# A change to a kernel

A Trainium2 kernel in Tile. Each change is traced through the code before it is run; then its result is given, and at the end why.

## The inputs

From the reference program:

~~~python
D_MODEL = 1024
BATCH = 1
SEQ = 1024
DEPTH = 1
D_MIX = D_MODEL
HEAD_DIM = 64
N_Q_HEADS = (D_MIX // 2) // HEAD_DIM
N_KV_HEADS = 2
Q_PER_KV = N_Q_HEADS // N_KV_HEADS
D_ATTN = N_Q_HEADS * HEAD_DIM
D_KV = N_KV_HEADS * HEAD_DIM
WINDOW = 128
ATTN_BLOCK = 128
ROPE_THETA = 10000.0
D_S5 = D_MIX // 4
S5_GROUP = 16
S5_GROUPS = D_S5 // S5_GROUP
S5_STATE = 64
D_LRU = D_MIX - D_ATTN - D_S5
LRU_HEADS = 4
LRU_HEAD_DIM = D_LRU // LRU_HEADS
LRU_CONV = 4
LRU_C = 8.0
D_IN = D_ATTN + 2 * D_KV + D_S5 + 2 * D_LRU
SPLITS = (D_ATTN, D_ATTN + D_KV, D_ATTN + 2 * D_KV, D_ATTN + 2 * D_KV + D_S5, D_ATTN + 2 * D_KV + D_S5 + D_LRU)
D_FF = ((8 * D_MODEL // 3 + 127) // 128) * 128
FFN_CONV = 3
ALPHA = (2 * DEPTH) ** 0.25
BETA = (8 * DEPTH) ** -0.25
LN_EPS = 1e-5
RMS_EPS = 1e-6
kernel_name = 'hymba_swa_s5_rglru_deepnorm_trunk'
_first_inputs = setup_inputs
_narrow_inputs = setup_inputs
~~~

The reference program's inputs, by name, type and shape:

~~~text
x: float32 [1, 1024, 1024]
w_in: float32 [1, 1024, 1536]
b_in: float32 [1, 1536]
attn_sinks: float32 [1, 8]
s5_a_re: float32 [1, 16, 64]
s5_a_im: float32 [1, 16, 64]
s5_b_re: float32 [1, 16, 64, 16]
s5_b_im: float32 [1, 16, 64, 16]
s5_c_re: float32 [1, 16, 16, 64]
s5_c_im: float32 [1, 16, 16, 64]
s5_d: float32 [1, 256]
s5_log_dt: float32 [1, 16]
s5_glu_w: float32 [1, 256, 256]
s5_glu_b: float32 [1, 256]
lru_conv_w: float32 [1, 4, 256]
lru_conv_b: float32 [1, 256]
lru_wx: float32 [1, 4, 64, 64]
lru_bx: float32 [1, 256]
lru_wa: float32 [1, 4, 64, 64]
lru_ba: float32 [1, 256]
lru_a_param: float32 [1, 256]
mix_norm_g: float32 [1, 1024]
w_out: float32 [1, 1024, 1024]
b_out: float32 [1, 1024]
ln1_g: float32 [1, 1024]
ln1_b: float32 [1, 1024]
ffn_w_gate: float32 [1, 1024, 2816]
ffn_w_up: float32 [1, 1024, 2816]
ffn_conv_w: float32 [1, 3, 2816]
ffn_conv_b: float32 [1, 2816]
ffn_w_down: float32 [1, 2816, 1024]
ln2_g: float32 [1, 1024]
ln2_b: float32 [1, 1024]
~~~

## The kernel

This version passes the check below. Parts that the changes do not touch are left out, as marked.

~~~python
import itertools
import math
from contextlib import contextmanager
from contextlib import ExitStack
import concourse.bass as bass
import concourse.tile as tile
from concourse import mybir
from concourse._compat import with_exitstack
F32 = mybir.dt.float32
F32R = mybir.dt.float32r
I32 = mybir.dt.int32
AF = mybir.ActivationFunctionType
ALU = mybir.AluOpType
MULT, ADD, SUB, MAX, MIN = ALU.mult, ALU.add, ALU.subtract, ALU.max, ALU.min
AHEAD = 1
LAG = (0, 2, 3, 7)
NPRE = 17
ROUND = (0, 4, 1, 2, 5, 3)
NA, MS_BY = 0, "pppp"
WARM = 3
FIRST = ((0, 1), (0, 2), (1, 1), (1, 2), (2, 1), (2, 2), (0, 3))
CUT, SUMS_BY, PARTS_BY = 2, "pvpppvvp", "vvvppvvv"
ORDER = ('xr0', 'xr0', 'xr1', 'gg0', 'xr1', 'gg0', 'k0', 'gg1', 'k0', 'gg1', 'q0', 'q1', 'q0', 'q1', 'v0', 'q3', 'q2', 'q2', 'q3', 'v0')
AGENDA = {
    "ap": (91, 99, 101, 101, 101, 102, 102, 102, 102, 102, 103, 113),
    "q3": (24, 28, 28),
    "ms": (16, 19, 32, 40),
    "raw": (44, 142, 209),
    "q1": (13, 14, 14),
    "q0": (12, 12, 14),
    "zl": (22, 24, 24, 26, 30, 32, 34, 34),
    "w": (21, 40, 41, 48, 83, 83),
    "s5": (2, 2, 4, 4, 6, 6, 6, 9, 9, 11, 12, 12, 13, 29),
    "lru0": (3, 7, 10, 12, 12, 12, 12, 13, 15, 34),
    "xb": (103, 103, 104, 105, 105, 106, 107, 111),
    "v": (20, 26),
    "lru1": (9, 12, 12, 14, 17, 18, 20, 30, 34, 44),
    "q2": (17, 22, 26),
    "k": (10, 10, 11),
    "zi": (24, 30, 30, 34, 38, 40, 42, 42),
    "xp": (111, 111, 111, 112, 115, 116, 117, 118, 118, 119),
}
L = 1024
D = 1024
NK = D // 128
NB = L // 128
NFF = 22
NG = 16
CH = 16
NS = 64
NP = NG // 2
T5 = 8
NC5 = L // T5
ALPHA = 2.0 ** 0.25
LN_EPS = 1e-5
RMS_EPS = 1e-6
MAGIC = 12582912.0
LN2_HI = 0.693359375
LN2_LO = -2.12194440e-4
PI2_1 = 6.28125
PI2_2 = 0.0019340515136718750
PI2_3 = 1.2556659146e-06
ROWS = [("b_in", 12), ("s5_glu_b", 2), ("lru_conv_w", 8), ("lru_conv_b", 2), ("lru_bx", 2), ("lru_ba", 2),
        ("lru_a_param", 2), ("mix_norm_g", 8), ("ln1_g", 8), ("ln1_b", 8), ("ffn_conv_w", 66), ("ffn_conv_b", 22)]
ROW0 = {}
# ... lines 66 to 69 left out
NROWS = _r
class Trunk:
    def __init__(self, ctx, tc, I):
        self.tc, self.nc, self.I = tc, tc.nc, I
        self.wq, self.wraw, self.wpair = [], {}, {}
        self.sq = {}
        self.n_load = self.n_split = self.n_got = 0
        P = lambda name, bufs, **kw: ctx.enter_context(tc.tile_pool(name=name, bufs=bufs, **kw))
        self.cst = P("cst", 1)
        self.sm = P("sm", 1)
        self.s4 = P("s4", 47)
        self.yp = P("yp", 3)
        self.ps_ = P("ps", 8, space=bass.MemoryType.PSUM)
        self.dr = P("dr", 1, space=bass.MemoryType.DRAM)
    def big(self, shape, name, dt=F32):
        return self.s4.tile(shape, dt, tag="s4", name=name)
    def ps(self, shape, name):
        return self.ps_.tile(shape, F32, tag="ps", name=name)
    def small(self, shape, name, dt=F32):
        n = 4
        for s in shape[1:]:
            n *= s
        for lim, bufs in ((64, 64), (512, 12)):
            if n <= lim:
                return self.sm.tile(shape, dt, tag=f"sm{lim}", name=name, bufs=bufs)
        return self.big(shape, name, dt)
    def T(self, out, in_):
        k = in_.shape[0]
        self.nc.tensor.transpose(out, in_, self.ident[:k, :k])
    def col(self, name, i=0):
        j = ROW0[name] + i
        return self.cols[:, j:j + 1]
    def split(self, hi, lo, src, scale=None, e=None):
        nc = self.nc
        e = e or nc.vector
        if scale is None:
            self.hi = nc.scalar.activation(hi, src, AF.Copy)
            e.tensor_tensor(out=lo, in0=src, in1=hi.bitcast(F32), op=SUB)
        else:
            nc.scalar.activation(hi, src, AF.Copy, scale=scale)
            nc.vector.scalar_tensor_tensor(out=lo, in0=src, scalar=scale, in1=hi.bitcast(F32), op0=MULT, op1=SUB)
    @contextmanager
    def after(self, ins):
        if ins is None:
            yield
            return
        bb = self.nc.cur_bb.bb.instructions
        last = bb[-1]
        yield
        bb = self.nc.cur_bb.bb.instructions
        k = next(i for i in reversed(range(len(bb))) if bb[i] is last) + 1
        dep = mybir.DependencyInfo(mybir.DependencyClass.NoSync, mybir.DependencyReason.DATA)
        for i in bb[k:]:
            self.tc.add_manual_dep(i, ins.name, dep, reason="after")
    def mm3(self, out, a, b, first, last, more=False):
        nc = self.nc
        (ah, al), (bh, bl) = a, b
        self.mm = nc.tensor.matmul(out, ah, bh, start=first, stop=False, skip_group_check=more)
        nc.tensor.matmul(out, ah, bl, start=False, stop=False, skip_group_check=more)
        nc.tensor.matmul(out, al, bh, start=False, stop=last, skip_group_check=more)
    def wplan(self, *units):
        self.wq.extend(units)
    def w_cols(self, name, f):
        return self.I[name][f], None
    def w_rows(self, name, kt, scale=None):
        return self.I[name][0, kt * 128:(kt + 1) * 128, :], scale
    def wload(self, n):
        while self.n_load < min(n, len(self.wq)):
            src, _ = self.wq[self.n_load]
            raw = self.big(list(src.shape), "wraw")
            self.nc.sync.dma_start(out=raw, in_=src)
            self.wraw[self.n_load] = raw
            self.n_load += 1
    def wsplit(self, n):
        while self.n_split < min(n, len(self.wq)):
            i = self.n_split
            self.wload(i + 1)
            raw = self.wraw.pop(i)
            sh = list(raw.shape)
            hi, lo = self.big(sh, "whi", F32R), self.big(sh, "wlo", F32R)
            sc = self.wq[i][1]
            self.split(hi, lo, raw, sc and self.col(*sc))
            self.wpair[i] = (hi, lo)
            self.n_split += 1
    def wget(self, ahead=2):
        i = self.n_got
        self.n_got += 1
        self.wsplit(i + 1 + ahead)
        self.wload(self.n_split + 2)
        return self.wpair.pop(i)
    def consts(self):
        nc, I = self.nc, self.I
        c = self.cst.tile([128, 392 + NROWS], F32, name="pack")
        nc.sync.dma_start(out=c, in_=I["pack"])
        self.ident, self.mask = c[:, 0:128], c[:, 128:384]
        self.sinks, self.cols = c[:, 384:392], c[:, 392:392 + NROWS]
        self.ones = self.cst.tile([128, 2], F32, name="ones")
        nc.gpsimd.memset(self.ones, 1.0)
        self.mhalf = self.cst.tile([128, 8], F32, name="mhalf")
        nc.gpsimd.memset(self.mhalf, -0.5)
    def acc_exp(self, out, x, nm):
        nc = self.nc
        v = nc.vector
        sh = list(x.shape)
        t = lambda s, dt=F32: self.small(sh, f"{nm}_{s}", dt)
        xc, n, r, p, e = t("x"), t("n"), t("r"), t("p"), t("e", I32)
        v.tensor_scalar(xc, x, -87.0, 88.0, MAX, MIN)
        v.tensor_scalar(n, xc, 1.4426950408889634, MAGIC, MULT, ADD)
        v.tensor_scalar(n, n, MAGIC, None, SUB)
        v.scalar_tensor_tensor(r, n, -LN2_HI, xc, MULT, ADD)
        v.scalar_tensor_tensor(r, n, -LN2_LO, r, MULT, ADD)
        v.tensor_scalar(p, r, 1.0 / 5040, None, MULT)
        for k in (720, 120, 24, 6, 2, 1):
            v.scalar_tensor_tensor(p, p, 1.0 / k, r, ADD, MULT)
        v.tensor_scalar(e, n, 127.0, 8388608.0, ADD, MULT)
        v.scalar_tensor_tensor(out, p, 1.0, e.bitcast(F32), ADD, MULT)
    def cmul(self, orr, oi, a, b, shape, nm, eng=None, eng2=None):
        e = eng or self.nc.vector
        e2 = eng2 or e
        (ar, ai), (br, bi) = a, b
# ... lines 190 to 195 left out
        e.tensor_tensor(out=t1, in0=ai, in1=bi, op=MULT)
        e.tensor_tensor(out=orr, in0=orr, in1=t1, op=SUB)
        e2.tensor_tensor(out=oi, in0=ar, in1=bi, op=MULT)
        e2.tensor_tensor(out=t2, in0=ai, in1=br, op=MULT)
        e2.tensor_tensor(out=oi, in0=oi, in1=t2, op=ADD)
    def s5_loads(self):
        nc, I = self.nc, self.I
        self.s5p = self.big([128, 536], "s5pack")
        nc.sync.dma_start(out=self.s5p, in_=I["s5_pack"])
        self.s5dd = self.big([2 * CH, NP, CH], "s5dd")
        nc.sync.dma_start(out=self.s5dd, in_=I["s5_dd"])
    def s5(self, ud):
        nc, I = self.nc, self.I
        v, po, S = nc.vector, nc.gpsimd, self.small
        prm = self.s5p[:, 0:24]
        br, bi, Cr, Ci = (self.s5p[:, 24 + i * 128:152 + i * 128].rearrange("p (r c) -> p r c", c=CH) for i in range(4))
# ... lines 212 to 214 left out
        lam_re = S([128, NP], "s5lr")
        v.tensor_scalar(lam_re, a_re, -1e-4, None, MIN)
        ang, n, r = S([128, NP], "s5ang"), S([128, NP], "s5n"), S([128, NP], "s5r")
        v.tensor_tensor(out=ang, in0=dt, in1=lam_im, op=MULT)
        v.tensor_scalar(n, ang, 1.0 / (2 * math.pi), MAGIC, MULT, ADD)
        v.tensor_scalar(n, n, MAGIC, None, SUB)
        v.scalar_tensor_tensor(r, n, -PI2_1, ang, MULT, ADD)
        v.scalar_tensor_tensor(r, n, -PI2_2, r, MULT, ADD)
        v.scalar_tensor_tensor(r, n, -PI2_3, r, MULT, ADD)
        v.tensor_scalar(r, r, math.pi, -math.pi, MIN, MAX)
        x = S([128, NP], "s5x")
        v.tensor_tensor(out=x, in0=dt, in1=lam_re, op=MULT)
        yield
        snh, sn, cs, q = S([128, NP], "s5snh"), S([128, NP], "s5sn"), S([128, NP], "s5cs"), S([128, NP], "s5q")
        nc.scalar.activation(snh, r, AF.Sin, scale=0.5)
        nc.scalar.activation(sn, r, AF.Sin)
        decay = S([128, NP], "s5dec")
# ... lines 232 to 252 left out
        for m in (1, 2, 4):
            sh = [128, NP, m]
            self.cmul(Pr[:, :, m + 1:2 * m + 1], Pi[:, :, m + 1:2 * m + 1],
                      (Pr[:, :, 1:m + 1], Pi[:, :, 1:m + 1]),
                      (Pr[:, :, m:m + 1].to_broadcast(sh), Pi[:, :, m:m + 1].to_broadcast(sh)), sh, f"s5p{m}")
        v.tensor_scalar(nr, Pr[:, :, 1], 1.0, None, SUB)
        v.tensor_tensor(out=cr, in0=nr, in1=lam_re, op=MULT)
        v.tensor_tensor(out=t, in0=Pi[:, :, 1], in1=lam_im, op=MULT)
# ... lines 261 to 263 left out
        v.tensor_tensor(out=t, in0=nr, in1=lam_im, op=MULT)
        v.tensor_tensor(out=ci, in0=ci, in1=t, op=SUB)
        v.tensor_tensor(out=ci, in0=ci, in1=den, op=MULT)
        sh = [128, NP, CH]
        Br, Bi = S(sh, "s5Br"), S(sh, "s5Bi")
        self.cmul(Br, Bi, (br, bi), (cr.unsqueeze(2).to_broadcast(sh), ci.unsqueeze(2).to_broadcast(sh)), sh, "s5bb")
        yield
        sh = [128, NP, T5, CH]
        pw = lambda X, o: X[:, :, o:o + T5].unsqueeze(3).to_broadcast(sh)
        bc = lambda X: X.unsqueeze(2).to_broadcast(sh)
        CAr, CAi = self.big(sh, "s5CAr"), self.big(sh, "s5CAi")
# ... lines 275 to 295 left out
        WT = []
# ... lines 297 to 316 left out
        CA = []
# ... lines 318 to 361 left out
        U, H = self.s5U, []
# ... lines 363 to 392 left out
        dy = self.dr.tile([NG, CH, T5, NC5], F32, name="dy")
        yg = []
        for h in range(2):
            Y = self.big([128, 8, NC5], f"s5Y{h}")
# ... lines 397 to 440 left out
    def s5_bounce(self, h, ud):
        nc = self.nc
        nc.sync.dma_start(out=self.du[h * 8:h * 8 + 8].rearrange("g c j t -> (g c) (j t)"),
                          in_=ud.rearrange("p j t -> p (j t)"))
        Ut = self.big([128, 8, NC5], f"s5U{h}")
        for k in range(T5):
            nc.sync.dma_start(out=Ut[k * CH:(k + 1) * CH],
                              in_=self.du[h * 8:h * 8 + 8, :, T5 - 1 - k, :].rearrange("g c t -> c g t"))
        self.s5U.append(Ut)
# ... lines 450 to 454 left out
            pt = self.ps([128, 4, 128], "xp")
# ... lines 456 to 463 left out
    def quads(self, n):
        return tuple([self.big([128, 2, 512], f"{n}{s}", F32R) for _ in range(4)] for s in "hl")
    def proj_half(self, W, X, hf, nm):
        hi, lo = W
        p = self.ps([128, 512], nm)
        xh, xl = X[hf]
        for k in range(NK):
            j, i = divmod(k, 2)
            self.mm3(p, (hi[:, k, :], lo[:, k, :]), (xh[j][:, i, :], xl[j][:, i, :]), k == 0, k == NK - 1)
        return p
    def in_half(self, W, f, hf, t, func=AF.Identity):
        p = self.proj_half(W, self.X, hf, "pin")
        self.nc.scalar.activation(t[:, hf * 512:(hf + 1) * 512], p, func, bias=self.col("b_in", f))
    def lru_setup(self):
        nc, I = self.nc, self.I
        v, S = nc.vector, self.small
        lw = self.cst.tile([128, 2, 2, 128], F32, name="lw")
# ... lines 481 to 498 left out
        self.lc = self.cst.tile([128, 2], F32, name="lc")
        self.lnc = self.cst.tile([128, 2], F32, name="lnc")
        v.tensor_scalar(self.lc, sp, 4.0, None, MULT)
        v.tensor_scalar(self.lnc, sp, -4.0, None, MULT)
        self.lb = self.cst.tile([128, 4], F32, name="lb")
        self.lh = [self.cst.tile([128, 1], F32, name=f"lh{i}") for i in range(2)]
        j = ROW0["lru_bx"]
        v.tensor_scalar(self.lb, self.cols[:, j:j + 4], 0.5, None, MULT)
    def lru(self, xr, hf):
# ... lines 508 to 511 left out
        T = [{}, {}]
        xcs = []
        def conv(i):
            if i == 0:
                xcs.append(self.big([128, 2, 512], "lxc"))
            xc = xcs[0][:, i]
            cw = lambda k: self.col("lru_conv_w", 2 * k + i)
            v.tensor_scalar(xc, xr[i][:, s], cw(3), self.col("lru_conv_b", i), MULT, ADD)
            for k in (2, 1, 0):
                d = 3 - k
                a = 0 if hf else d
                v.scalar_tensor_tensor(xc[:, a:], xr[i][:, o + a - d:o + 512 - d], cw(k), xc[:, a:], MULT, ADD)
            T[i]["xc"] = xc
        def gates(i):
            xc = T[i]["xc"]
            g = self.big([128, 2, 512], "lg")
            for q, w, b in ((0, self.lw[1], self.lb[:, 2 + i:3 + i]), (1, self.lw[0], self.lb[:, i:i + 1])):
                p = self.ps([128, 512], "lp")
                nc.tensor.matmul(p, w[:, i, :], xc, start=True, stop=True)
                nc.scalar.activation(g[:, q], p, AF.Tanh, scale=0.5, bias=b)
            am = self.big([128, 2, 512], "lam")
            c, n = self.lc[:, i:i + 1], self.lnc[:, i:i + 1]
            nc.scalar.activation(am[:, 0], g[:, 0], AF.Exp, scale=n, bias=n)
            nc.scalar.activation(g[:, 0], g[:, 0], AF.Tanh, scale=c, bias=c)
            nc.scalar.activation(am[:, 1], am[:, 0], AF.Square)
            T[i].update(g=g, am=am)
        def mids(i):
            t = T[i]
            v.scalar_tensor_tensor(t["am"][:, 1], t["am"][:, 1], 1.0, t["g"][:, 0], ADD, MULT)
            v.scalar_tensor_tensor(t["g"][:, 1], t["g"][:, 1], 1.0, t["xc"], ADD, MULT)
# ... lines 542 to 552 left out
        for i in range(2):
            m = T[i]["am"][:, 1]
            nc.scalar.activation(m, m, AF.Sqrt)
            if hf == 0:
                nc.gpsimd.memset(m[:, 0:1], 1.0)
        yield
        for i in range(2):
# ... lines 560 to 572 left out
    def rope0(self, t):
        sw = self.big([128, L], "rsw")
        for q in range(4):
            o = (q ^ 1) * 32
            self.nc.sync.dma_start(out=sw[q * 32:q * 32 + 32, :], in_=t[o:o + 32, :])
        return sw
    def rope1(self, t, sw):
        nc = self.nc
        nc.vector.tensor_tensor(out=t, in0=t, in1=self.cos, op=MULT)
        nc.gpsimd.tensor_tensor(out=sw, in0=sw, in1=self.sin, op=MULT)
        nc.vector.tensor_tensor(out=t, in0=t, in1=sw, op=ADD)
    def halves(self, t, nm):
        hi, lo = self.big([128, L], nm + "h", F32R), self.big([128, L], nm + "l", F32R)
        self.split(hi, lo, t)
        return hi, lo
    def stack_k(self, hl):
        self.kd = []
        for g in range(2):
            ts = [self.big([128, L], f"kd{g}", F32R) for _ in range(2)]
            for t, x in zip(ts, hl):
                for q in range(2):
                    self.nc.sync.dma_start(out=t.bitcast(F32)[q * 64:q * 64 + 64, :],
                                           in_=x.bitcast(F32)[g * 64:g * 64 + 64, :])
            self.kd.append(ts)
    def stack_q(self, hl):
        dma = self.nc.sync.dma_start
        b = self.big([128, L], "qb", F32R)
        h, l, o = (t.bitcast(F32) for t in hl + (b,))
        dma(out=o[0:64, :], in_=h[64:128, :])
        dma(out=o[64:128, :], in_=l[64:128, :])
        dma(out=h[64:128, :], in_=l[0:64, :])
        self.q += [hl[0], b]
    def turn(self, t, nm):
        sw = self.rope0(t)
        yield
        self.rope1(t, sw)
        hl = self.halves(t, nm)
        yield
        (self.stack_k if nm == "k" else self.stack_q)(hl)
        yield
    def v_tok(self, vt, h):
        if h == 0:
            self.v = [[self.big([128, NB, 2, 64], "vtok", F32R) for _ in range(2)] for _ in range(2)]
            for t in self.v[0] + self.v[1]:
                self.nc.gpsimd.memset(t.bitcast(F32)[:, :, 0], 0.0)
        pt = self.ps([128, 4, 128], "vp")
        for i in range(4):
            tb = h * 4 + i
            self.T(pt[:, i, :], vt[:, tb * 128:(tb + 1) * 128])
        for g in range(2):
            self.split(*(x[:, h * 4:h * 4 + 4, 1] for x in self.v[g]), pt[:, :, g * 64:g * 64 + 64])
    def at0(self, u):
        nc = self.nc
        v = nc.vector
        S = self.small
        tb, g = u["u"]
        qs = slice(tb * 128, (tb + 1) * 128)
        s0 = 0 if tb else 128
        k0 = tb * 128 - 128 + s0
        pr = [self.ps([128, 2, 256], f"sc{q}") for q in range(2)]
        for j in range(4):
            for i, k in enumerate(self.kd[g]):
                nc.tensor.matmul(pr[j // 2][:, j % 2, s0:], self.q[4 * g + j][:, qs], k[:, k0:k0 + 256 - s0],
                                 start=i == 0, stop=i == 1)
        sm = self.big([128, 4, 256], "smx")
        mx, dn, es = S([128, 4], "mx"), S([128, 4], "dn"), S([128, 4], "es")
        sk = self.sinks[:, g * 4:g * 4 + 4]
        for hp in range(2):
            for q in range(2):
                j = hp * 2 + q
                v.tensor_tensor_reduce(out=sm[:, j, s0:], in0=pr[hp][:, q, s0:], in1=self.mask[:, s0:], scale=1.0,
                                       scalar=-3.0e38, op0=ADD, op1=MAX, accum_out=mx[:, j:j + 1])
        v.scalar_tensor_tensor(mx, mx, 0.125, sk, MULT, MAX)
        v.tensor_tensor(out=es, in0=sk, in1=mx, op=SUB)
        v.tensor_scalar(mx, mx, -1.0, None, MULT)
        for j in range(4):
            nc.scalar.activation(sm[:, j, s0:], sm[:, j, s0:], AF.Exp, scale=0.125, bias=mx[:, j:j + 1],
                                 accum_out=dn[:, j:j + 1])
        nc.scalar.activation(es, es, AF.Exp)
        v.tensor_tensor(out=dn, in0=dn, in1=es, op=ADD)
        v.reciprocal(dn, dn)
        for j in range(NA):
            nc.scalar.activation(sm[:, j, s0:], sm[:, j, s0:], AF.Copy, scale=dn[:, j:j + 1])
        p = sm[:, NA:, s0:]
        nc.gpsimd.tensor_tensor(out=p, in0=p, in1=dn[:, NA:].unsqueeze(2).to_broadcast([128, 4 - NA, 256 - s0]), op=MULT)
        u.update(sm=sm, cs=(0, 1) if tb else (1,))
    def at1(self, u):
        sm = u.pop("sm")
        pT = u["pT"] = [self.big([128, 2, 4, 128], "pT", F32R) for _ in range(2)]
        for c in u["cs"]:
            pt = self.ps([128, 4, 128], "ptp")
            for j in range(4):
                self.T(pt[:, j, :], sm[:, j, c * 128:(c + 1) * 128])
            self.split(pT[0][:, c], pT[1][:, c], pt)
    def at2(self, u):
        nc, (tb, g), cs = self.nc, u["u"], u["cs"]
        ph, pl = u.pop("pT")
        py = self.ps([128, 2, 128], "py")
        vh, vl = (x[:, tb - 1:tb + 1] if tb else x[:, 0:1] for x in self.v[g])
        mms = [(q, i, v, p[:, c, q::2]) for q in range(2) for i, c in enumerate(cs) for v, p in ((vh, ph), (vh, pl), (vl, ph))]
        for n, (q, i, v, p) in enumerate(mms[6 * len(cs) // 2:-1] + mms[:3 * len(cs)] + mms[-1:]):
            w = v[:, i, 0 if q else 1:].rearrange("p z d -> p (z d)")
            nc.tensor.matmul(py if q else py[0:64], w, p, start=n == 0, stop=n + 1 == len(mms))
        c = slice(tb % 4 * 128, (tb % 4 + 1) * 128)
        hi, lo = (X[2 * g + tb // 4][:, :, c] for X in self.MA)
        nc.scalar.activation(hi, py, AF.Copy)
        nc.vector.tensor_tensor(out=lo, in0=py, in1=hi.bitcast(F32), op=SUB)
        y = self.yp.tile([128, 2, 128], F32, tag="y", name="y")
        nc.scalar.activation(y, py, AF.Square)
        s = self.small([128, 128], "ysq")
        nc.gpsimd.tensor_tensor(out=s, in0=y[:, 0], in1=y[:, 1], op=ADD)
        if g:
            nc.gpsimd.tensor_tensor(out=s, in0=s, in1=self.ss_a.pop(tb), op=ADD)
        self.ss_a[tb] = s
    def at3(self, u):
        nc, (tb, g) = self.nc, u["u"]
        if g:
            p = self.ps([128, 1], "ssp")
            nc.tensor.matmul(p, self.ss_a.pop(tb), self.ones[:, 0:1], start=True, stop=True)
            a = self.small([128, 1], "ssq")
            nc.vector.tensor_scalar(a, p, ALPHA ** 2 / 512, ALPHA ** 2 * RMS_EPS, MULT, ADD)
            self.rsqrt(self.r[0][:, tb:tb + 1], a)
    def sumsq0(self, ys, key):
        sq = self.big([128, 2, 512], "sq")
        for i, y in enumerate(ys):
            self.nc.scalar.activation(sq[:, i], y, AF.Square)
        self.nc.gpsimd.tensor_tensor(out=sq[:, 0], in0=sq[:, 0], in1=sq[:, 1], op=ADD)
        self.sq[key] = sq
    def sumsq1(self, key, n, r):
        nc = self.nc
        sq = self.sq.pop(key)
        p = self.ps([128, 4], "ssp")
        for t in range(4):
            nc.tensor.matmul(p[:, t:t + 1], sq[:, 0, t * 128:(t + 1) * 128], self.ones[:, 0:1], start=True, stop=True)
        a = self.small([128, 4], "ssa")
        nc.vector.tensor_scalar(a, p, ALPHA ** 2 / n, ALPHA ** 2 * RMS_EPS, MULT, ADD)
        self.rsqrt(r, a)
    def rsqrt(self, r, a):
        self.pow(r, a)
        self.newton(r, a)
    def pow(self, r, a):
        self.nc.gpsimd.tensor_tensor(out=r, in0=a, in1=self.mhalf[:, :a.shape[1]], op=ALU.pow)
    def newton(self, r, a):
        v = self.nc.vector
        t = self.small(list(a.shape), "rst")
        if a.shape[1] == 1:
            v.scalar_tensor_tensor(t, r, a, r, MULT, MULT)
        else:
            v.tensor_tensor(out=t, in0=r, in1=a, op=MULT)
            v.tensor_tensor(out=t, in0=t, in1=r, op=MULT)
        v.tensor_scalar(t, t, -0.5, 1.5, MULT, ADD)
        v.tensor_tensor(out=r, in0=r, in1=t, op=MULT)
    def bcast(self, name):
        t = self.big([128, D], name)
        self.nc.sync.dma_start(out=t, in_=self.I[name].to_broadcast([128, D]))
        return t
    def z_load(self, tb):
        z = self.big([128, D], f"z{tb}")
        self.nc.sync.dma_start(out=z, in_=self.I["x"][0, tb * 128:(tb + 1) * 128, :])
        self.z.append(z)
    def z_init(self, tb):
        z = self.z[tb]
        self.nc.gpsimd.tensor_tensor(out=z, in0=z, in1=self.bo, op=ADD)
    def out_group(self, kts, W, M, r, tb):
        nc = self.nc
        mh, ml = M
        c = slice(tb % 4 * 128, (tb % 4 + 1) * 128)
        for h in range(2):
            s = slice(h * 512, (h + 1) * 512)
            p = self.ps([128, 512], "po")
            for i, kt in enumerate(kts):
                j, e = 2 * (kt // 2 % 2) + tb // 4, kt % 2
                self.mm3(p, (mh[j][:, e, c], ml[j][:, e, c]), (W[i][0][:, s], W[i][1][:, s]), i == 0, i == len(kts) - 1)
            nc.vector.scalar_tensor_tensor(self.z[tb][:, s], p, r[:, tb:tb + 1], self.z[tb][:, s], MULT, ADD)
    def ln_stats(self, bn, eps, sqrt=False):
        v, S = self.nc.vector, self.small
        mv, r = S([128, 2], "mv"), S([128, 1], "rs")
        v.bn_aggr(mv, bn)
        a = S([128, 1], "lna")
        v.tensor_scalar(a, mv[:, 1:2], eps, None, ADD)
        if sqrt:
            self.nc.scalar.activation(r, a, AF.Sqrt)
            v.reciprocal(r, r)
        else:
            self.pow(r, a)
        return mv, a, r
    def x1_block(self, tb):
        nc = self.nc
        po = nc.gpsimd
        h, src = tb // 4, self.z[tb]
        nc.sync.dma_start(out=self.x1d[tb], in_=src)
# ... lines 764 to 770 left out
        for q in range(2):
            pt = self.ps([128, 4, 128], "xp")
            for i in range(4):
                k = q * 4 + i
                self.T(pt[:, i, :], src[:, k * 128:(k + 1) * 128])
            for j in range(2):
                f = self.F[q, h][j][:, c]
                for i in range(2):
                    k = q * 4 + 2 * j + i
                    nc.scalar.activation(f[:, i, :], pt[:, 2 * j + i, :], AF.Identity, scale=self.col("ln1_g", k),
                                         bias=self.col("ln1_b", k))
                if (q, h) != (0, 1):
                    hi, lo = (X[j][:, c] for X in self.B["b", q, h])
                    nc.scalar.activation(hi, f, AF.Copy)
                    po.tensor_tensor(out=lo, in0=f, in1=hi.bitcast(F32), op=SUB)
    def x1_blocks(self):
        for tb in range(NB):
            self.x1_block(tb)
            yield
    def t_blocks(self):
        cs = (0, CUT), (CUT, 4)
        eng = {"v": self.nc.vector, "p": self.nc.gpsimd}
        for i, c in enumerate(cs):
            for j, t in enumerate((1, 3, 2, 4)):
                self.x1_sums(t, c, eng[SUMS_BY[4 * i + j]])
            yield
        for i, t in enumerate((2, 1, 3, 4)):
            for j, c in enumerate(cs):
                self.x1_parts(t, c, eng[PARTS_BY[2 * i + j]])
                yield
    def raw_steps(self):
        while True:
            self.raws(self.n_raw + 1)
            yield
    def part_steps(self):
        while True:
            self.a_parts(self.n_part + 1)
            yield
    def x1_sums(self, n, c, e):
        a, b, o = {1: ((0, 1), (0, 0), (0, 0)), 2: ((1, 1), (0, 0), (1, 1)), 3: ((1, 1), (0, 1), (0, 1)),
                   4: ((1, 0), (1, 1), (1, 0))}[n]
        for j in range(2):
            a_, b_, o_ = (self.F[k][j][:, c[0]:c[1]] for k in (a, b, o))
            e.tensor_tensor(out=o_, in0=a_, in1=b_, op=SUB)
    def x1_parts(self, n, c, e):
        k = {1: (0, 0), 2: (1, 1), 3: (0, 1), 4: (1, 0)}[n]
        if ("t", n) not in self.B:
            self.B["t", n] = tuple([self.big([128, 4, 2, 128], f"xt{n}", F32R) for _ in range(2)] for _ in range(2))
        for j in range(2):
            hi, lo = (X[j][:, c[0]:c[1]] for X in self.B["t", n])
            src = self.F[k][j][:, c[0]:c[1]]
            self.nc.scalar.activation(hi, src, AF.Copy)
            e.tensor_tensor(out=lo, in0=src, in1=hi.bitcast(F32), op=SUB)
    def a_sums(self, n):
        po = self.nc.gpsimd
        (a11, a12), (a21, a22) = ((w[:, 0:4, :], w[:, 4:8, :]) for w in self.raw[n])
        s12, s34 = self.big([128, 2, 4, 128], "s12"), self.big([128, 2, 4, 128], "s34")
        s1, s2, s3, s4 = s12[:, 0], s12[:, 1], s34[:, 0], s34[:, 1]
        po.tensor_tensor(out=s1, in0=a21, in1=a22, op=ADD)
        po.tensor_tensor(out=s2, in0=s1, in1=a11, op=SUB)
        po.tensor_tensor(out=s3, in0=a11, in1=a21, op=SUB)
        po.tensor_tensor(out=s4, in0=a12, in1=s2, op=SUB)
        return {1: s1, 2: s2, 3: s3, 4: s4}
    A_OF = {1: ("a", 0, 0), 2: ("a", 0, 1), 3: ("s", 4), 4: ("a", 1, 1), 5: ("s", 1), 6: ("s", 2), 7: ("s", 3)}
    B_OF = {1: ("b", 0, 0), 2: ("b", 1, 0), 3: ("b", 1, 1), 4: ("t", 4), 5: ("t", 1), 6: ("t", 2), 7: ("t", 3)}
    def plan_ffn(self):
        order = list(FIRST)
        for n in range(NFF):
            order += [(n + (p == 0), p or 1) for p in (6, 2, 5, 7, 0, 3, 4)
                      if (n + (p == 0), p or 1) not in FIRST and (p or n + 1 < NFF)]
        self.prods, self.parts, self.raw, self.ssum, self.F, self.B = order, {}, {}, {}, {}, {}
        self.n_raw = self.n_part = 0
        self.GF = GF = [(0, 1)] + [tuple(range(i, i + 4)) for i in range(2, NFF, 4)]
        self.x1d = self.dr.tile([NB, 128, D], F32, name="x1d")
        self.hd = [self.dr.tile([128, L], F32, name=f"hd{f}") for f in range(NFF)]
    def raws(self, n):
        while self.n_raw < min(n, NFF):
            i = self.n_raw
            name = ("ffn_w_gate", "ffn_w_up")[i % 2]
            self.raw[i] = [self.big([128, NK, 128], f"raw{j}") for j in range(2)]
            for j in range(2):
                self.nc.sync.dma_start(out=self.raw[i][j], in_=self.I[name][i // 2 * 2 + j])
            self.n_raw += 1
    def a_parts(self, n):
        while self.n_part < min(n, len(self.prods)):
            s, p = self.prods[self.n_part]
            self.raws(s + 1)
            k = self.A_OF[p]
            if k[0] == "a":
                src = self.raw[s][k[1]][:, 4 * k[2]:4 * k[2] + 4, :]
            else:
                if s not in self.ssum:
                    self.ssum[s] = self.a_sums(s)
                src = self.ssum[s][k[1]]
            t = self.big([128, 2, 4, 128], "apart", F32R)
            self.split(t[:, 0], t[:, 1], src)
            self.parts[s, p] = t
            self.n_part += 1
    def product(self, s, p, ps, first):
        t = self.parts.pop((s, p))
        bh, bl = self.B[self.B_OF[p]]
        for k in range(4):
            j, i = divmod(k, 2)
            self.mm3(ps, (t[:, 0, k, :], t[:, 1, k, :]), (bh[j][:, :, i, :], bl[j][:, :, i, :]),
                     first and k == 0, k == 3, not first)
    def gate_up(self, i, S):
        nc = self.nc
        v = nc.vector
        s, p = self.prods[i]
        t = S.setdefault(s, {})
        apart = s < 3
        half = lambda n: t.setdefault(n, self.big([128, 2, 512], f"fo{n}"))
        add = lambda o, a, b: v.tensor_tensor(out=o, in0=a, in1=b, op=ADD)
        copy = lambda o, a: nc.scalar.activation(o, a, AF.Copy)
        early = p == 3 and 6 not in t
        if p in (1, 2, 7) or early:
            ps = self.ps([128, 512], "pg")
            first = True
        elif p == 6:
            ps, first = (self.ps([128, 512], "pg"), True) if apart else (t["T"], False)
        else:
            ps, first = t["Q" if p == 4 else "T"], False
        self.product(s, p, ps, first)
        if p == 1:
            copy(half("a")[:, 0], ps)
            if not apart:
                t["T"] = ps
        elif p == 2:
            add(ps, t["a"][:, 0], ps)
            self.gate_up_out(s, S, 0, 0, ps)
        elif p == 6:
            t[6], t["T"] = True, ps
            if apart:
                add(t["a"][:, 1], t["a"][:, 0], ps)
            else:
                copy(t["a"][:, 1], ps)
        elif p == 5:
            if apart:
                add(half("b")[:, 0], t["a"][:, 0], ps)
            else:
                copy(half("b")[:, 0], ps)
            if "p3" in t:
                c = t["p3"]
                nc.gpsimd.tensor_tensor(out=c, in0=c, in1=t["b"][:, 0], op=ADD)
                self.gate_up_out(s, S, 0, 1, c)
        elif p == 7:
            t["Q"] = ps
            add(t["b"][:, 1], t["b"][:, 0], ps)
            self.gate_up_out(s, S, 1, 1, t["b"][:, 1])
        elif p == 4:
            add(ps, t["a"][:, 1], ps)
            self.gate_up_out(s, S, 1, 0, ps)
        elif early:
            t["p3"] = self.big([128, 512], "fop")
            copy(t["p3"], ps)
        else:
            if apart:
                add(ps, t["a"][:, 0], ps)
            self.gate_up_out(s, S, 0, 1, ps)
    def gate_up_out(self, s, S, j, hf, x):
        nc = self.nc
        t = S[s - s % 2]
        one = slice(hf * 512, hf * 512 + 512)
        if s % 2 == 0:
            if ("c", j) not in t:
                t["c", j] = self.big([128, L], f"fc{j}")
                t["tail", j] = self.small([128, 2], "tail")
            if hf and ("done", j) not in t:
                t["wait", j] = x
                return
            self.conv(s + j, x, t["c", j], t["tail", j], hf)
            if hf == 0:
                t["done", j] = True
                if ("wait", j) in t:
                    self.conv(s + j, t.pop(("wait", j)), t["c", j], t["tail", j], 1)
        else:
            c = t["c", j]
            e = nc.gpsimd if j and hf else nc.vector
            e.tensor_tensor(out=c[:, one], in0=c[:, one], in1=x, op=MULT)
            t["n", j] = t.get(("n", j), 0) + 1
            if t["n", j] == 2:
                nc.sync.dma_start(out=self.hd[s - 1 + j], in_=c)
    def conv(self, f, g, c, tail, hf):
        nc = self.nc
        v = nc.vector
        o = hf * 512
        cw = lambda k: self.col("ffn_conv_w", NFF * k + f)
        nc.scalar.activation(c[:, o:o + 512], g, AF.Identity, scale=cw(2), bias=self.col("ffn_conv_b", f))
        if hf:
            for k, i, d in ((1, 1, 0), (0, 0, 0), (0, 1, 1)):
                x = c[:, o + d:o + d + 1]
                nc.scalar.activation(x, tail[:, i:i + 1], AF.Identity, scale=cw(k), bias=x)
        else:
            nc.scalar.activation(tail, g[:, 510:512], AF.Copy)
        for k in (1, 0):
            d = 2 - k
            v.scalar_tensor_tensor(c[:, o + d:o + 512], g[:, 0:512 - d], cw(k), c[:, o + d:o + 512], MULT, ADD)
        nc.scalar.activation(c[:, o:o + 512], c[:, o:o + 512], AF.Silu)
    D_ORDER = (1, 7, 6, 2, 5, 3, 4)
    def plan_down(self):
        self.GD = ((0, 1, 2), (3, 4, 5), (6, 7, 8))
        self.ditems = [(g, p, f) for g in range(len(self.GD)) for p in self.D_ORDER for f in self.GD[g]]
        self.draw, self.dsum, self.dparts = {}, {}, {}
        self.n_dp = 0
    def d_load(self, f, i):
        o = 2 * f + i
        for n, src in (("h", self.hd[o]), ("d", self.I["ffn_w_down"][0, o * 128:(o + 1) * 128, :])):
            if (n, f, i) not in self.draw:
                t = self.draw[n, f, i] = self.big([128, L], f"{n}{i}")
                self.nc.sync.dma_start(out=t, in_=src)
    def d_sums(self, f):
        if f in self.dsum:
            return
        po = self.nc.gpsimd
        self.d_load(f, 0)
        self.d_load(f, 1)
# ... lines 987 to 990 left out
        po.tensor_tensor(out=s[:, one], in0=h1[:, two], in1=h2[:, two], op=ADD)
        e.tensor_tensor(out=t[:, one], in0=d1[:, two], in1=d1[:, one], op=SUB)
        po.tensor_tensor(out=h1[:, two], in0=h1[:, one], in1=h1[:, two], op=SUB)
        e.tensor_tensor(out=d1[:, two], in0=d2[:, two], in1=d1[:, two], op=SUB)
    def d_parts(self, n):
        po = self.nc.gpsimd
        one, two = slice(0, 512), slice(512, 1024)
        sub = lambda o, a, b: po.tensor_tensor(out=o, in0=a, in1=b, op=SUB)
        while self.n_dp < min(n, len(self.ditems)):
            g, p, f = self.ditems[self.n_dp]
# ... lines 1001 to 1021 left out
            if p == 7:
                del R["h", f, 0], R["d", f, 0]
            elif p == 6:
                sub(s[:, two], raw("h", 1)[:, one], s[:, two])
                sub(t[:, two], raw("d", 1)[:, one], t[:, two])
            elif p == 3:
                del R["d", f, 1]
            elif p == 4:
                del R["h", f, 1], self.dsum[f]
            self.n_dp += 1
    def d_product(self, i, ps):
        g, p, f = self.ditems[i]
        a, b = self.dparts.pop((p, f))
        fs = self.GD[g]
        for c in range(4):
            s = slice(c * 128, (c + 1) * 128)
            self.mm3(ps[c], (a[:, 0, s], a[:, 1, s]), (b[:, 0], b[:, 1]), f == fs[0], f == fs[-1])
# ... lines 1039 to 1057 left out
        add = lambda o, a, e=nc.gpsimd: e.tensor_tensor(out=o, in0=o, in1=a, op=ADD)
# ... lines 1059 to 1095 left out
    def x1_load(self, tb):
        self.z[tb] = self.big([128, D], f"z{tb}")
        self.nc.sync.dma_start(out=self.z[tb], in_=self.x1d[tb])
    def down(self, H, W, tb, s):
        nc = self.nc
        c = slice(tb * 128, (tb + 1) * 128)
        p = self.ps([128, s.stop - s.start], "pd")
        for i in range(len(H)):
            self.mm3(p, (H[i][0][:, c], H[i][1][:, c]), (W[i][0][:, s], W[i][1][:, s]), i == 0, i == len(H) - 1)
        nc.vector.tensor_tensor(out=self.z[tb][:, s], in0=p, in1=self.z[tb][:, s], op=ADD)
    def run(self, out):
        self.mixers()
        self.ffn(out)
    def mixers(self):
# ... lines 1110 to 1115 left out
        self.r = [self.cst.tile([128, NB], F32, name=f"r{n}") for n in "asl"]
# ... lines 1117 to 1123 left out
        W = [tuple(self.big([128, NK, 128], f"u{n}{h}", F32R) for n in "hl") for h in range(2)]
        def load_x(hf, *qs):
            for q in qs:
                t = xs[hf, q] = self.big([128, 2, 512], "xin")
                for i in ((0, 1), (1, 2)) if (hf, q) == (0, 0) else ((0, 2),):
                    nc.sync.dma_start(out=t[:, i[0]:i[1]], in_=I["x_t"][hf, :, 2 * q + i[0]:2 * q + i[1], :])
        def load_w(h, a, b):
            if a == 0:
                ws[h] = self.big([128, NK, 128], "uraw")
            return nc.sync.dma_start(out=ws[h][:, a:b], in_=I["w_in"][6 + h][:, a:b])
        def split_x(hf, q):
            t, (hi, lo) = xs.pop((hf, q)), self.X[hf]
            for i in ((0, 1), (1, 2)) if (hf, q) == (0, 0) else ((0, 2),):
                self.split(*(x[:, i[0]:i[1]] for x in (hi[q], lo[q], t)))
        def split_w(h, a, b):
            self.split(*(x[:, a:b] for x in W[h] + (ws[h],)))
        first = load_w(0, 0, 2)
# ... lines 1141 to 1152 left out
        self.du = self.dr.tile([NG, CH, T5, NC5], F32, name="du")
        self.s5U = []
        def u_out(h, hf, p):
            nc.scalar.activation(ud[h][:, :, hf * 64:hf * 64 + 64], p.rearrange("p (c j) -> p j c", j=T5),
                                 AF.Identity, bias=self.col("b_in", 6 + h))
        def u_half(h, hf):
            u_out(h, hf, self.proj_half(W[h], self.X, hf, "pud"))
# ... lines 1160 to 1184 left out
        W = None
# ... lines 1186 to 1211 left out
        def turn(nm, i):
            yield from self.turn(done.pop((nm, i)), nm)
        def values():
            self.v_tok(at["v", 0], 0)
            yield
            self.v_tok(done.pop(("v", 0)), 1)
            yield
        def ms_split():
            MS.extend(self.quads("ms"))
            for m in range(4):
                y = (self.ys5 + self.gg)[m]
                for h in range(2):
                    j = m // 2 * 2 + h
                    self.split(MS[0][j][:, m % 2, :], MS[1][j][:, m % 2, :], y[:, h * 512:(h + 1) * 512],
                               e=nc.gpsimd if MS_BY[m] == "p" else None)
                yield
        def z_load():
            self.bo = self.bcast("b_out")
            nc.scalar.activation(self.bo, self.bo, AF.Copy, scale=1.0 / ALPHA)
            for tb in range(NB):
                self.z_load(tb)
                yield
        def z_init():
            for tb in range(NB):
                self.z_init(tb)
                yield
            del self.bo
        def w_out():
            for kts, n in (((4, 5), 1), ((6, 7), 2)):
                W = [self.wget(1), self.wget(0)]
                fill.extend((kts, W, MS, r[n], tb) for tb in range(NB))
                yield
            for i in range(4):
                self.wsplit(self.n_got + i + 1)
                yield
        gens = {"s5": gs5, "lru0": self.lru(xr, 0), "lru1": self.lru(xr, 1), "k": turn("k", 0),
                "v": values(), "q0": turn("q", 0), "q1": turn("q", 1), "q2": turn("q", 2), "q3": turn("q", 3),
                "xb": self.x1_blocks(), "raw": self.raw_steps(), "xp": self.t_blocks(), "ap": self.part_steps(),
                "zl": z_load(), "zi": z_init(), "ms": ms_split(), "w": w_out()}
        def side(t):
            with self.after(self.mm.ins):
                for n, g in gens.items():
                    for _ in range(AGENDA[n].count(t)):
                        next(g, None)
        self.side = side
        for j in range(NPRE):
# ... lines 1258 to 1261 left out
        for i in range(len(units) + LAG[-1]):
            for k in ROUND:
                if k < 4 and 0 <= i - LAG[k] < len(units):
                    stages[k](units[i - LAG[k]])
                elif k == 4 and i:
                    side(16 + 2 * i)
                elif k == 5 and NPRE + i < len(steps):
                    project(NPRE + i)
                elif k == 5 and fill:
                    self.out_group(*fill.pop(0))
        while fill:
            self.out_group(*fill.pop(0))
        Wa = [self.wget(0) for _ in range(4)]
        for tb in range(NB):
            self.out_group((0, 1, 2, 3), Wa, MA, r[0], tb)
            z = self.z[tb]
            bn = self.small([128, 2, 6], "st")
            for h in range(2):
                nc.vector.bn_stats(bn[:, h], z[:, h * 512:(h + 1) * 512])
            mv, a, rs = self.ln_stats(bn, LN_EPS / ALPHA ** 2)
            self.newton(rs, a)
            nc.vector.tensor_scalar(z, z, mv[:, 0:1], rs, SUB, MULT)
            side(100 + tb)
    def ffn(self, out):
        nc = self.nc
        S = {}
        n = len(self.prods)
        self.plan_down()
        res = self.x1_res()
        fl = range(2 * len(self.GD) * 3, NFF)
        srcs = [s for f in fl for s in (self.hd[f], self.I["ffn_w_down"][0, f * 128:(f + 1) * 128, :])]
        self.wq, self.n_load, self.n_split, self.n_got = [(s, None) for s in srcs], 0, 0, 0
        for i in range(n):
            self.a_parts(i + (1 if i < 8 else 4))
            self.gate_up(i, S)
            self.side(110 + i)
            self.raws(self.prods[min(i + 9, n - 1)][0] + 1)
            if i >= n // 3:
                next(res, None)
            if i == n - 7:
                self.d_load(0, 0)
                self.d_load(0, 1)
            if i == n - 6:
                self.d_load(1, 0)
                self.d_load(2, 0)
            if i == n - 5:
                self.d_load(1, 1)
                self.d_load(2, 1)
            if i >= n - 3:
                self.d_parts(i - n + 4)
            if n - 5 <= i < n - 2:
                self.d_sums(i - n + 5)
        self.z, self.acc = {}, {}
        nd, last = len(self.ditems), len(self.GD) - 1
        for i, (g, p, f) in enumerate(self.ditems):
            fs = self.GD[g]
            k = self.D_ORDER.index(p)
            if f == fs[0]:
                ps = [self.ps([128, 512], "pd") for _ in range(4)]
            self.d_parts(i + 4)
            self.d_product(i, ps)
            j = fs.index(f)
            if g < last:
# ... lines 1325 to 1351 left out
        HW = [self.wget(0) for _ in range(8)]
        st = {}
        def norm(tb):
# ... lines 1355 to 1359 left out
            o = self.big([128, D], "o")
            for h, e in enumerate((nc.gpsimd if tb == NB - 3 else nc.vector, nc.gpsimd)):
                s = slice(h * 512, (h + 1) * 512)
                nc.scalar.activation(z[:, s], z[:, s], AF.Identity, scale=r, bias=m)
                e.tensor_tensor(out=z[:, s], in0=z[:, s], in1=g2[:, s], op=MULT)
                e.tensor_tensor(out=o[:, s], in0=z[:, s], in1=b2[:, s], op=ADD)
# ... lines 1366 to 1370 left out
        for tb in range(NB):
# ... lines 1372 to 1374 left out
            for h, s in enumerate(cs):
                self.down(HW[0::2], HW[1::2], tb, s)
                nc.vector.bn_stats(bn[:, h], z[:, s])
                if h == 0 and tb:
                    with self.after(self.mm.ins):
                        norm(tb - 1)
            st[tb] = self.ln_stats(bn, LN_EPS, True)
        mv, a, r = st[tb]
        for s in hs:
            nc.vector.scalar_tensor_tensor(z[:, s], z[:, s], mv[:, 0:1], g2[:, s], SUB, MULT)
        self.newton(r, a)
        o = self.big([128, D], "o")
# ... lines 1387 to 1389 left out
@with_exitstack
def trunk_kernel(ctx: ExitStack, tc: tile.TileContext, ins, out):
    Trunk(ctx, tc, ins).run(out)
def lay_out(inputs):
    import numpy as np
# ... lines 1395 to 1399 left out
    d = qi + 128 - si
    mask = np.where((d >= 0) & (d < 128), 0.0, -1.0e30).astype(f32)
    g = {n: np.asarray(inputs[n]) for n in _INS}
    cols = np.concatenate([g[n].reshape(-1, 128) for n, _ in ROWS]).T
    sinks = np.broadcast_to(g["attn_sinks"], (128, 8))
    pair = lambda a: a.reshape(NP, 128, -1).transpose(1, 0, 2)
    ldt = np.repeat(g["s5_log_dt"][0], NS).reshape(NP, 128).T
# ... lines 1407 to 1422 left out
    out.update({
# ... lines 1424 to 1427 left out
        "cos": np.tile(cos, (4, 1)), "sin": np.concatenate([-sin, sin, -sin, sin]),
    })
    return {n: np.ascontiguousarray(a) for n, a in out.items()}
_INS = ['x', 'w_in', 'b_in', 'attn_sinks', 's5_a_re', 's5_a_im', 's5_b_re', 's5_b_im', 's5_c_re', 's5_c_im',
# ... lines 1432 to 1434 left out
_OUTS = [((1, 1024, 1024), 'float32')]
def kernel(**inputs):
# ... lines 1437 to 1442 left out
    arrays, ins, outs = {}, {}, []
    for name, a in lay_out(inputs).items():
        arrays[f"in_{name}_dram"] = a
        ins[name] = nc.dram_tensor(f"in_{name}_dram", a.shape, _mybir.dt.from_np(a.dtype), kind="ExternalInput").ap()
    for i, (shape, dtype) in enumerate(_OUTS):
        dt = _mybir.dt.from_np(_np.dtype(dtype))
        outs.append(nc.dram_tensor(f"out_{i}_dram", shape, dt, kind="ExternalOutput").ap())
# ... lines 1450 to 1455 left out
~~~

## The check

Each version is built for the chip and then run in the instruction-level simulator with its race detector on. The run must end, and the outputs must be finite and agree with the reference within bounds. A version can fail by a data race, a semaphore race, a deadlock, NaN or inf, wrong values, a read of memory that it has not written, or a refusal by the build. The simulator fills memory that was never written with NaN and refuses most reads of bytes that still belong to an earlier tile. Tile gives a tile its slot at its first write; tiles of one tag take their slots in the order in which the code first writes them, while other ready work may be reordered; a deadlock over slots is found when the kernel is built.

## Change 1, to the kernel above

~~~diff
--- before.py
+++ after.py
@@ -16,9 +16,9 @@
 LAG = (0, 2, 3, 7)
 NPRE = 17
 ROUND = (0, 4, 1, 2, 5, 3)
-NA, MS_BY = 0, "pppp"
+MS_BY = "pppp"
 WARM = 3
-FIRST = ((0, 1), (0, 2), (1, 1), (1, 2), (2, 1), (2, 2), (0, 3))
+FIRST = ((0, 1), (0, 2), (1, 1), (1, 2), (2, 1), (2, 2), (0, 3), (0, 6), (1, 6), (0, 5), (1, 5), (0, 7), (0, 4), (1, 7), (1, 3), (1, 4))
 CUT, SUMS_BY, PARTS_BY = 2, "pvpppvvp", "vvvppvvv"
 ORDER = ('xr0', 'xr0', 'xr1', 'gg0', 'xr1', 'gg0', 'k0', 'gg1', 'k0', 'gg1', 'q0', 'q1', 'q0', 'q1', 'v0', 'q3', 'q2', 'q2', 'q3', 'v0')
 AGENDA = {
@@ -38,7 +38,7 @@
     "q2": (17, 22, 26),
     "k": (10, 10, 11),
     "zi": (24, 30, 30, 34, 38, 40, 42, 42),
-    "xp": (111, 111, 111, 112, 115, 116, 117, 118, 118, 119),
+    "xp": (111, 111, 111, 112, 115, 116, 118, 119, 121, 122),
 }
 L = 1024
 D = 1024
@@ -162,7 +162,9 @@
         c = self.cst.tile([128, 392 + NROWS], F32, name="pack")
         nc.sync.dma_start(out=c, in_=I["pack"])
         self.ident, self.mask = c[:, 0:128], c[:, 128:384]
-        self.sinks, self.cols = c[:, 384:392], c[:, 392:392 + NROWS]
+        self.cols = c[:, 392:392 + NROWS]
+        self.nsinks = self.cst.tile([128, 8], F32, name="nsinks")
+        nc.gpsimd.tensor_scalar(self.nsinks, c[:, 384:392], -1.0, None, MULT)
         self.ones = self.cst.tile([128, 2], F32, name="ones")
         nc.gpsimd.memset(self.ones, 1.0)
         self.mhalf = self.cst.tile([128, 8], F32, name="mhalf")
@@ -635,26 +637,21 @@
                 nc.tensor.matmul(pr[j // 2][:, j % 2, s0:], self.q[4 * g + j][:, qs], k[:, k0:k0 + 256 - s0],
                                  start=i == 0, stop=i == 1)
         sm = self.big([128, 4, 256], "smx")
-        mx, dn, es = S([128, 4], "mx"), S([128, 4], "dn"), S([128, 4], "es")
-        sk = self.sinks[:, g * 4:g * 4 + 4]
-        for hp in range(2):
-            for q in range(2):
-                j = hp * 2 + q
-                v.tensor_tensor_reduce(out=sm[:, j, s0:], in0=pr[hp][:, q, s0:], in1=self.mask[:, s0:], scale=1.0,
-                                       scalar=-3.0e38, op0=ADD, op1=MAX, accum_out=mx[:, j:j + 1])
-        v.scalar_tensor_tensor(mx, mx, 0.125, sk, MULT, MAX)
-        v.tensor_tensor(out=es, in0=sk, in1=mx, op=SUB)
-        v.tensor_scalar(mx, mx, -1.0, None, MULT)
+        mx, dn = S([128, 4], "mx"), S([128, 4], "dn")
+        k1 = max(s0, 1)
+        sk = self.nsinks[:, g * 4:g * 4 + 4]
+        nc.scalar.activation(sm[:, :, k1 - 1:k1], sk.unsqueeze(2), AF.Copy)
         for j in range(4):
-            nc.scalar.activation(sm[:, j, s0:], sm[:, j, s0:], AF.Exp, scale=0.125, bias=mx[:, j:j + 1],
+            v.tensor_tensor_reduce(out=sm[:, j, k1:], in0=pr[j // 2][:, j % 2, k1:], in1=self.mask[:, k1:], scale=-0.125,
+                                   scalar=sk[:, j:j + 1], op0=ADD, op1=MIN, accum_out=mx[:, j:j + 1])
+        for j in range(4):
+            nc.scalar.activation(sm[:, j, k1 - 1:], sm[:, j, k1 - 1:], AF.Exp, scale=-1.0, bias=mx[:, j:j + 1],
                                  accum_out=dn[:, j:j + 1])
-        nc.scalar.activation(es, es, AF.Exp)
-        v.tensor_tensor(out=dn, in0=dn, in1=es, op=ADD)
         v.reciprocal(dn, dn)
-        for j in range(NA):
-            nc.scalar.activation(sm[:, j, s0:], sm[:, j, s0:], AF.Copy, scale=dn[:, j:j + 1])
-        p = sm[:, NA:, s0:]
-        nc.gpsimd.tensor_tensor(out=p, in0=p, in1=dn[:, NA:].unsqueeze(2).to_broadcast([128, 4 - NA, 256 - s0]), op=MULT)
+        p = sm[:, :, s0:]
+        if not s0:
+            nc.gpsimd.memset(sm[:, :, 0:1], 0.0)
+        nc.gpsimd.tensor_tensor(out=p, in0=p, in1=dn.unsqueeze(2).to_broadcast([128, 4, 256 - s0]), op=MULT)
         u.update(sm=sm, cs=(0, 1) if tb else (1,))
     def at1(self, u):
         sm = u.pop("sm")
@@ -835,7 +832,7 @@
     B_OF = {1: ("b", 0, 0), 2: ("b", 1, 0), 3: ("b", 1, 1), 4: ("t", 4), 5: ("t", 1), 6: ("t", 2), 7: ("t", 3)}
     def plan_ffn(self):
         order = list(FIRST)
-        for n in range(NFF):
+        for n in range(2, NFF):
             order += [(n + (p == 0), p or 1) for p in (6, 2, 5, 7, 0, 3, 4)
                       if (n + (p == 0), p or 1) not in FIRST and (p or n + 1 < NFF)]
         self.prods, self.parts, self.raw, self.ssum, self.F, self.B = order, {}, {}, {}, {}, {}
@@ -878,7 +875,6 @@
         v = nc.vector
         s, p = self.prods[i]
         t = S.setdefault(s, {})
-        apart = s < 3
         half = lambda n: t.setdefault(n, self.big([128, 2, 512], f"fo{n}"))
         add = lambda o, a, b: v.tensor_tensor(out=o, in0=a, in1=b, op=ADD)
         copy = lambda o, a: nc.scalar.activation(o, a, AF.Copy)
@@ -886,29 +882,20 @@
         if p in (1, 2, 7) or early:
             ps = self.ps([128, 512], "pg")
             first = True
-        elif p == 6:
-            ps, first = (self.ps([128, 512], "pg"), True) if apart else (t["T"], False)
         else:
             ps, first = t["Q" if p == 4 else "T"], False
         self.product(s, p, ps, first)
         if p == 1:
             copy(half("a")[:, 0], ps)
-            if not apart:
-                t["T"] = ps
+            t["T"] = ps
         elif p == 2:
             add(ps, t["a"][:, 0], ps)
             self.gate_up_out(s, S, 0, 0, ps)
         elif p == 6:
-            t[6], t["T"] = True, ps
-            if apart:
-                add(t["a"][:, 1], t["a"][:, 0], ps)
-            else:
-                copy(t["a"][:, 1], ps)
+            t[6] = True
+            copy(t["a"][:, 1], ps)
         elif p == 5:
-            if apart:
-                add(half("b")[:, 0], t["a"][:, 0], ps)
-            else:
-                copy(half("b")[:, 0], ps)
+            copy(half("b")[:, 0], ps)
             if "p3" in t:
                 c = t["p3"]
                 nc.gpsimd.tensor_tensor(out=c, in0=c, in1=t["b"][:, 0], op=ADD)
@@ -924,8 +911,6 @@
             t["p3"] = self.big([128, 512], "fop")
             copy(t["p3"], ps)
         else:
-            if apart:
-                add(ps, t["a"][:, 0], ps)
             self.gate_up_out(s, S, 0, 1, ps)
     def gate_up_out(self, s, S, j, hf, x):
         nc = self.nc
@@ -1297,7 +1282,8 @@
             self.side(110 + i)
             self.raws(self.prods[min(i + 9, n - 1)][0] + 1)
             if i >= n // 3:
-                next(res, None)
+                with self.after(self.mm.ins):
+                    next(res, None)
             if i == n - 7:
                 self.d_load(0, 0)
                 self.d_load(0, 1)
~~~

### Trace

1. The hunks in order.
 - Constants: `NA` goes. `FIRST` grows from 7 to 16 (s, p) pairs. The last entries of `"xp"` move from 117, 118, 118, 119 to 118, 119, 121, 122.
 - `consts`: `self.sinks` becomes a tile `nsinks` [128, 8] in pool `cst`, written by GpSimd as minus the sinks.
 - `at0`: the sink becomes one extra column of `sm` (tag `s4`). The reduce uses scale -0.125 and MIN, `es` is dropped, and a memset of column 0 is added.
 - `plan_ffn`: the loop starts at n = 2.
 - `gate_up`: `apart` goes, so the bank of p = 1 is always kept as `t["T"]` (tag `ps`, 8 slots) and p = 6 accumulates there.
 - `ffn`: `next(res, None)` runs under `self.after(self.mm.ins)`.

2. `nsinks`: does anything read it before its write? `nc.gpsimd.tensor_scalar(self.nsinks, c[:, 384:392], -1.0, None, MULT)` follows the DMA into `c`. Both operands are in SBUF, so GpSimd can access them. The only printed reader is `sk = self.nsinks[...]` in `at0`, and the printed lines hold no other reader of `sinks`. Closed.

3. `at0` for tb = 0: s0 = 128 and k1 = 128. The Copy writes columns 127:128 of four rows with -sink, and the reduce writes 128:256 from `pr`, whose matmuls wrote `s0:`. Exp covers 127:256, all written. `p` is 128:256 and `cs` is (1,), so `at1` transposes columns 128:256 only. Closed by `cs=(0, 1) if tb else (1,)`.

4. `at0` for tb > 0: s0 = 0 and k1 = 1. Column 0 takes -sink in place of a score. Does that lose a key? `d = qi + 128 - si` with si = 0 gives d >= 128, and the mask keeps only d < 128, so that key is always masked. After Exp, `nc.gpsimd.memset(sm[:, :, 0:1], 0.0)` sets its probability to 0, and the multiply covers 0:256. Closed.

5. The softmax arithmetic. If the reduce computes (score + mask) * -0.125, unmasked entries are -score/8, masked ones about +1.25e29, and `mx` is min(-sink, -score/8), which is minus the row maximum. Exp with scale -1.0 and bias `mx` gives exp(score/8 - max), 0 for masked entries and exp(sink - max) in the extra column. `dn` thereby includes the sink. The other reading (scale before the mask) would break this. The Trainium skill does not say where the scale sits, so a small risk stays open. The per-partition scalar `sk[:, j:j + 1]` is an SBUF [128, 1] operand, which VectorE accepts.

6. The product list by index i: 0 (0,1), 1 (0,2), 2 (1,1), 3 (1,2), 4 (2,1), 5 (2,2), 6 (0,3), 7 (0,6), 8 (1,6), 9 (0,5), 10 (1,5), 11 (0,7), 12 (0,4), 13 (1,7), 14 (1,3), 15 (1,4). The loop then adds (2,6), (2,5), (2,7), (3,1), (2,3), (2,4), then (3,6), (3,2) and so on, up to n = 21, where (22,1) is cut by `n + 1 < NFF`. Each of the 22 * 7 = 154 products occurs once.

7. The sums without `apart`. For s = 0, T holds M1, then M1+M6 copied to `a[1]`, then M1+M6+M5 copied to `b[0]`. `(0,3)` at i = 6 is early (6 is not in `t`) and takes its own bank. At i = 9 `p3` is added to `b[0]`. `(0,7)` opens Q, and `(0,4)` adds to Q and then `a[1]`. For s = 1, `(1,3)` at i = 14 finds `t[6]` set, so it accumulates in T: M1+M6+M5+M3. The algebra matches the removed branches.

8. `gate_up_out` order. The first half for j = 0 is convolved at i = 1 and multiplied at i = 3. The second is convolved at i = 9 and multiplied at i = 14. For j = 1, i = 11 stores `("wait", 1)`, i = 12 convolves both halves, and i = 13 and i = 15 multiply them. `("c", 1)` exists at i = 11, before its use at i = 13. Closed.

9. PSUM slots. T0, T1 and T2 are held from i = 0, 2 and 4, and Q0 and Q1 from i = 11 and 13. The transient banks are those of p = 2 and the early p = 3. T0 ends at i = 9, before Q0 opens. At most four are held long, plus transients, within 8 slots. One group per bank keeps `first` from clearing another group's written-bits. Closed.

10. Are the right operands written before each product? `self.B_OF` maps 6 to ("t", 2), 5 to ("t", 1), 7 to ("t", 3) and 4 to ("t", 4). These tiles are filled by `t_blocks`, one `next` per entry of `"xp"`. Call 1 does the sums for blocks 0:2 and call 2 the sums for 2:4. Calls 3 and 4 do the parts of t2, calls 5 and 6 t1, calls 7 and 8 t3, and calls 9 and 10 t4, each pair being (0, CUT) and then (CUT, 4) with CUT = 2.

11. When each call is made. In `ffn`, `self.gate_up(i, S)` comes before `self.side(110 + i)`, so a call at 110 + i is traced after product i.
 - t2: calls 3 and 4 at 111 and 112, i = 1 and 2; first read at i = 7.
 - t1: 115 and 116, i = 5 and 6; first read at i = 9.
 - t3: 118 and 119, i = 8 and 9; first read at i = 11.
 - t4: 121 and 122, i = 11 and 12; first read at i = 12, by `(0, 4)`.
 The second half of t4 is therefore traced after `gate_up(12)`.

12. Does the product at i = 12 need that half? `product` passes `bh[j][:, :, i, :]` and `bl[j][:, :, i, :]`. The tile is [128, 4, 2, 128], so the read spans all four blocks (512 columns). After call 9 only blocks 0:2 have a writer. Blocks 2:4 of all four t4 tiles (two hi, two lo) are written by call 10, `X[j][:, c[0]:c[1]]` with c = (2, 4), in side(122).

13. Could the half have been filled earlier? `side` advances a generator only by `AGENDA[n].count(t)`, and the printed `ffn` loop reaches 122 only at i = 12. `("t", 4)` is created and written only in `x1_parts`. The old table checks the count: there `(0, 4)` stood at i = 10 and the last call at 119, i = 9, just in time. Lines of `x1_block`, `x1_res` and `project` are left out, but `x1_res` starts only at i = 51. Tile derives dependencies from traced accesses, so the later write is ordered after this read and cannot supply it.

14. What the read meets. The t4 tiles took `s4` slots at call 9. With 47 rotating slots the bytes of blocks 2:4 are most likely an earlier tile's, else never written. Either is the refused or NaN read.

15. The `ffn` hunk: each instruction of `res` gains a NoSync edge to an already traced matmul, which does not depend on later `res` work. No printed line makes a cycle. The `s4` occupancy cannot be totalled, since `x1_res` is left out.

16. Weighing. The read at i = 12 of t4 blocks 2:4 occurs on every schedule. The scale order in step 5 and slot pressure are only possible faults. The forecast is a read of unwritten or stale bytes at product (0, 4).

Verdict before the run: it reads memory that it has not written, or goes out of bounds (chance of passing: 4 in 100).

### Result

The version read memory that it had not written, or went out of bounds.

~~~text
RuntimeError: Attempt to read data for sbuf tensor xt4_4056 (id: 578) accessed memory that's potentially conflicting with
  - xf01_3604 (line 85, id: 528)
~~~

## Trying a fix

Steps 12 to 14 found this. The message's `xt4_4056` (id 578) is a t4 tile, read by `(0, 4)`; `xf01_3604` (id 528), likely `F[0, 1]`, is the earlier tile in its slot, and line 85 is named with that one. Call 10 must move to 121.

~~~diff
--- before.py
+++ after.py
@@ -39,5 +39,5 @@
     "k": (10, 10, 11),
     "zi": (24, 30, 30, 34, 38, 40, 42, 42),
-    "xp": (111, 111, 111, 112, 115, 116, 118, 119, 121, 122),
+    "xp": (111, 111, 111, 112, 115, 116, 118, 119, 121, 121),
 }
 L = 1024
~~~

Both t4 calls now run in `side(121)`, after product 11 and before product 12, so all four blocks are written before the read. The t2, t1 and t3 calls already precede their readers. Call 10 takes no new tile, so slot demand hardly moves. The failing version got through the build. What remains is a fault hidden behind this read: the scale order in `at0` or a wrong sum would show in the values. Chance of passing: 90 in 100.

The patched version passed the check.

The run confirms that tracing both t4 calls before product 12 removes the refused read, and that the values then agree; the patched version was not run on a chip. This cures the fault. It gives up the one-product spacing between t4's two halves. Placing `(1, 3)` before `(0, 4)` in `FIRST` would be another place, untested, so the "must" of the try, that call 10 must move to 121, is too strict: call 10 only has to be traced before `(0, 4)`. That `xf01` is `F[0, 1]` rests on left-out lines.

## Why change 1 failed

The check's text gives the rule: most reads of bytes that still belong to an earlier tile are refused. The code gives the order: `self.gate_up(i, S)` stands before `self.side(110 + i)`, so a fill that `side(110 + i)` makes must be traced at a smaller i than the product that reads it. Before the change `(0, 4)` stood at i = 10 and the last call at i = 9. On a chip (not run) the matmuls would take leftover bytes as operand, because the proper write comes later in program order.

The trace in hindsight. Steps 10 to 13 decided it, by placing the ten `"xp"` calls against the product list. Recounted, the list positions, the 154 products, the old i = 10 and the start of `x1_res` at i = 51 hold. Step 14 left open whether the bytes were an earlier tile's or never written; the message settles it as an earlier tile's. Step 5 left the place of the scale open; the patched version keeps those `at0` lines, and its outputs agree with the reference in the simulator. Step 9 names only p = 2 and the early p = 3 as transient banks and leaves out the `xp` banks that `x1_block` takes in `side(111)`; both versions get through the build, so this does not change its conclusion. Step 15 could not total the `s4` slots or see `x1_res`; the patched version has the same `after` and builds, so neither blocks it.

To carry over. When a product order or a hand-kept agenda of side steps is changed, list for each product the last agenda call that fills its operand, and check that the call is traced before the product, given that `side(110 + i)` follows `gate_up(i, S)`. Count every partial write whose bytes the read covers.
